# Residual update of the last output column block moved from the end of a layer into the start of the next, with matching start values for PSUM and the `x_updated` count

A Trainium2 kernel in raw Bass, reviewed for correctness before it was run.

## The reference

~~~python
import math
import jax
import jax.numpy as jnp
from jax import lax
import numpy as np
D_MODEL = 2048
BATCH = 1
SEQ = 256
DEPTH = 2
GLA_H = 4
GLA_DK = 64
GLA_DV = 128
GLA_GATE_RANK = 16
GLA_GATE_TAU = 16.0
GLA_CHUNK = 16
SSD_DINNER = 512
SSD_HD = 64
SSD_H = SSD_DINNER // SSD_HD
SSD_G = 2
SSD_N = 128
SSD_CONV = 4
SSD_CONV_DIM = SSD_DINNER + 2 * SSD_G * SSD_N
SSD_CHUNK = 64
MLA_H = 4
MLA_NOPE = 128
MLA_ROPE = 64
MLA_QK = MLA_NOPE + MLA_ROPE
MLA_V = 128
MLA_Q_LORA = 384
MLA_KV_LORA = 128
DIL_H = 4
DIL_HD = 128
DIL_CONFIGS = ((128, 1), (512, 4), (2048, 16))
DIL_MAX_W = 2048
Q_BLOCK = 128
ROPE_THETA = 10000.0
EPS = 1e-6
D_MIX = GLA_H * GLA_DV + SSD_DINNER + MLA_H * MLA_V + DIL_H * DIL_HD
IN_WIDTHS = (GLA_H * GLA_DV, SSD_DINNER, MLA_H * MLA_V, DIL_H * DIL_HD,
             GLA_H * GLA_DK, GLA_H * GLA_DK, GLA_H * GLA_DV, GLA_GATE_RANK,
             SSD_CONV_DIM, SSD_H,
             MLA_Q_LORA, MLA_KV_LORA, MLA_ROPE,
             DIL_H * DIL_HD, DIL_H * DIL_HD, DIL_H * DIL_HD)
N_IN = sum(IN_WIDTHS)
kernel_name = 'hybrid_gla_ssd_mla_dilated_parallel_heads'
def _split(u, widths):
    out, start = [], 0
    for w in widths:
        out.append(u[..., start:start + w])
        start += w
    return out
def _rmsnorm(x, g):
    xf = x.astype(jnp.float32)
    y = xf * lax.rsqrt(jnp.mean(xf * xf, axis=-1, keepdims=True) + EPS)
    return (y * g.astype(jnp.float32)).astype(x.dtype)
def _rope(x, pos):
    d = x.shape[-1]
    half = d // 2
    inv_freq = jnp.exp(-math.log(ROPE_THETA) * jnp.arange(half, dtype=jnp.float32) * (2.0 / d))
    ang = pos.astype(jnp.float32)[:, :, None] * inv_freq
    cos = jnp.cos(ang)[:, :, None, :]
    sin = jnp.sin(ang)[:, :, None, :]
    xf = x.astype(jnp.float32)
    x1, x2 = xf[..., :half], xf[..., half:]
    return jnp.concatenate([x1 * cos - x2 * sin, x2 * cos + x1 * sin], axis=-1).astype(x.dtype)
def _gla(q, k, v, log_a, norm_g):
    Bsz, S, H, DK = q.shape
    DV = v.shape[-1]
    C = GLA_CHUNK
    N = S // C
    def chunks(t):
        return t.astype(jnp.float32).reshape(Bsz, N, C, H, t.shape[-1]).transpose(0, 3, 1, 2, 4)
    qc = chunks(q) * (DK ** -0.5)
    kc = chunks(k)
    vc = chunks(v)
    bc = jnp.cumsum(chunks(log_a), axis=3)
    causal = jnp.tril(jnp.ones((C, C), bool))[:, :, None]
    diff = bc[:, :, :, :, None, :] - bc[:, :, :, None, :, :]
    decay = jnp.exp(jnp.where(causal, diff, -jnp.inf))
    attn = jnp.einsum('bhnid,bhnjd,bhnijd->bhnij', qc, kc, decay)
    o_intra = jnp.einsum('bhnij,bhnjv->bhniv', attn, vc)
    b_last = bc[:, :, :, -1, :]
    upd = jnp.einsum('bhncd,bhncv->bhndv', kc * jnp.exp(b_last[:, :, :, None, :] - bc), vc)
    def step(state, inp):
        dec, u = inp
        return state * dec[..., None] + u, state
    init = jnp.zeros((Bsz, H, DK, DV), jnp.float32)
    _, s_before = lax.scan(step, init, (jnp.moveaxis(jnp.exp(b_last), 2, 0), jnp.moveaxis(upd, 2, 0)))
    s_before = jnp.moveaxis(s_before, 0, 2)
    o_inter = jnp.einsum('bhncd,bhndv->bhncv', qc * jnp.exp(bc), s_before)
    o = (o_intra + o_inter).transpose(0, 2, 3, 1, 4).reshape(Bsz, S, H, DV)
    return _rmsnorm(o, norm_g).reshape(Bsz, S, H * DV)
def _segsum(x):
    T = x.shape[-1]
    xe = jnp.broadcast_to(x[..., :, None], x.shape + (T,))
    xe = jnp.where(jnp.tril(jnp.ones((T, T), bool), -1), xe, 0.0)
    ss = jnp.cumsum(xe, axis=-2)
    return jnp.where(jnp.tril(jnp.ones((T, T), bool)), ss, -jnp.inf)
def _ssd_scan(X, A, Bm, Cm):
    b, s, h, p = X.shape
    n = Bm.shape[-1]
    L = SSD_CHUNK
    c = s // L
    Xc = X.reshape(b, c, L, h, p)
    Bc = Bm.reshape(b, c, L, h, n)
    Cc = Cm.reshape(b, c, L, h, n)
    Ac = A.reshape(b, c, L, h).transpose(0, 3, 1, 2)
    A_cs = jnp.cumsum(Ac, axis=-1)
    Lm = jnp.exp(_segsum(Ac))
    y_diag = jnp.einsum('bclhn,bcshn,bhcls,bcshp->bclhp', Cc, Bc, Lm, Xc)
    decay_states = jnp.exp(A_cs[..., -1:] - A_cs)
    states = jnp.einsum('bclhn,bhcl,bclhp->bchpn', Bc, decay_states, Xc)
    def step(st, inp):
        dec, s_new = inp
        return st * dec[:, :, None, None] + s_new, st
    init = jnp.zeros((b, h, p, n), jnp.float32)
    _, prev = lax.scan(step, init, (jnp.moveaxis(jnp.exp(A_cs[..., -1]), 2, 0), jnp.moveaxis(states, 1, 0)))
    prev = jnp.moveaxis(prev, 0, 1)
    y_off = jnp.einsum('bclhn,bchpn,bhcl->bclhp', Cc, prev, jnp.exp(A_cs))
    return (y_diag + y_off).reshape(b, s, h, p)
def _ssd_mixer(xbc, dt_raw, z, conv_w, conv_b, dt_bias, A_log, D, norm_g):
    Bsz, S, _ = xbc.shape
    xpad = jnp.pad(xbc.astype(jnp.float32), ((0, 0), (SSD_CONV - 1, 0), (0, 0)))
    conv = jnp.broadcast_to(conv_b.astype(jnp.float32), (Bsz, S, SSD_CONV_DIM))
    for j in range(SSD_CONV):
        conv = conv + xpad[:, j:j + S, :] * conv_w[j].astype(jnp.float32)
    xbc = jax.nn.silu(conv)
    xs, Bm, Cm = _split(xbc, (SSD_DINNER, SSD_G * SSD_N, SSD_G * SSD_N))
    xs = xs.reshape(Bsz, S, SSD_H, SSD_HD)
    Bm = jnp.repeat(Bm.reshape(Bsz, S, SSD_G, SSD_N), SSD_H // SSD_G, axis=2)
    Cm = jnp.repeat(Cm.reshape(Bsz, S, SSD_G, SSD_N), SSD_H // SSD_G, axis=2)
    dt = jax.nn.softplus(dt_raw.astype(jnp.float32) + dt_bias.astype(jnp.float32))
    A = -jnp.exp(A_log.astype(jnp.float32))
    y = _ssd_scan(xs * dt[..., None], dt * A, Bm, Cm) + xs * D.astype(jnp.float32)[:, None]
    y = y.reshape(Bsz, S, SSD_DINNER) * jax.nn.silu(z.astype(jnp.float32))
    y = _rmsnorm(y.reshape(Bsz, S, SSD_G, SSD_DINNER // SSD_G), norm_g.reshape(SSD_G, SSD_DINNER // SSD_G))
    return y.reshape(Bsz, S, SSD_DINNER)
def _causal_attention(q, k, v):
    Bsz, S, H, dq = q.shape
    nb = S // Q_BLOCK
    scale = dq ** -0.5
    qb = q.reshape(Bsz, nb, Q_BLOCK, H, dq).transpose(1, 0, 2, 3, 4)
    kpos = jnp.arange(S)
    def one(args):
        qi, i = args
        s = jnp.einsum('bqhd,bkhd->bhqk', qi, k, preferred_element_type=jnp.float32) * scale
        qpos = i * Q_BLOCK + jnp.arange(Q_BLOCK)
        s = jnp.where(kpos[None, :] <= qpos[:, None], s, -jnp.inf)
        p = jax.nn.softmax(s, axis=-1)
        return jnp.einsum('bhqk,bkhd->bqhd', p.astype(v.dtype), v)
    o = lax.map(one, (qb, jnp.arange(nb)))
    return o.transpose(1, 0, 2, 3, 4).reshape(Bsz, S, H, v.shape[-1])
def _mla(c_q, c_kv, k_rope, positions, q_norm_g, kv_norm_g, w_uq, w_ukv, q_head_g, k_head_g):
    Bsz, S, _ = c_q.shape
    q = (_rmsnorm(c_q, q_norm_g) @ w_uq).reshape(Bsz, S, MLA_H, MLA_QK)
    kv = (_rmsnorm(c_kv, kv_norm_g) @ w_ukv).reshape(Bsz, S, MLA_H, MLA_NOPE + MLA_V)
    k_nope, v = kv[..., :MLA_NOPE], kv[..., MLA_NOPE:]
    k_r = jnp.broadcast_to(k_rope[:, :, None, :], (Bsz, S, MLA_H, MLA_ROPE))
    k = _rmsnorm(jnp.concatenate([k_nope, k_r], axis=-1), k_head_g)
    q = _rmsnorm(q, q_head_g)
    q = jnp.concatenate([q[..., :MLA_NOPE], _rope(q[..., MLA_NOPE:], positions)], axis=-1)
    k = jnp.concatenate([k[..., :MLA_NOPE], _rope(k[..., MLA_NOPE:], positions)], axis=-1)
    return _causal_attention(q, k, v).reshape(Bsz, S, MLA_H * MLA_V)
def _dilated_attention(q, k, v):
    Bsz, S, H, Dh = q.shape
    nb = S // Q_BLOCK
    scale = Dh ** -0.5
    pad = ((0, 0), (DIL_MAX_W, 0), (0, 0), (0, 0))
    kp = jnp.pad(k, pad)
    vp = jnp.pad(v, pad)
    qb = q.reshape(Bsz, nb, Q_BLOCK, H, Dh).transpose(1, 0, 2, 3, 4)
    rows = np.arange(Q_BLOCK)
    def one(args):
        qi, i = args
        t0 = i * Q_BLOCK
        scores, vals, sizes = [], [], []
        for (w, d) in DIL_CONFIGS:
            taps = np.arange(w // d + 1)
            idx = rows[:, None] + w - taps[None, :] * d
            start = t0 + DIL_MAX_W - w
            ks = lax.dynamic_slice_in_dim(kp, start, Q_BLOCK + w, axis=1)
            vs = lax.dynamic_slice_in_dim(vp, start, Q_BLOCK + w, axis=1)
            kg = jnp.take(ks, idx, axis=1)
            s = jnp.einsum('bqhd,bqjhd->bhqj', qi, kg, preferred_element_type=jnp.float32) * scale
            valid = (t0 + rows[:, None] - taps[None, :] * d) >= 0
            scores.append(jnp.where(valid, s, -jnp.inf))
            vals.append(jnp.take(vs, idx, axis=1))
            sizes.append(taps.shape[0])
        p = jax.nn.softmax(jnp.concatenate(scores, axis=-1), axis=-1)
        out = None
        for p_c, v_c in zip(_split(p, sizes), vals):
            o_c = jnp.einsum('bhqj,bqjhd->bqhd', p_c.astype(v_c.dtype), v_c)
            out = o_c if out is None else out + o_c
        return out
    o = lax.map(one, (qb, jnp.arange(nb)))
    return o.transpose(1, 0, 2, 3, 4).reshape(Bsz, S, H * Dh)
def setup_inputs(seed: int = 0) -> dict:
    key = jax.random.key(seed)
    ks = jax.random.split(key, 24)
    def nrm(k, shape, scale):
        return jax.random.normal(k, shape, jnp.float32) * scale
    def gain(k, n):
        return 1.0 + nrm(k, (DEPTH, n), 0.02)
    x = nrm(ks[0], (BATCH, SEQ, D_MODEL), 1.0)
    offs = jax.random.randint(ks[1], (BATCH, 1), 0, SEQ, dtype=jnp.int32)
    positions = offs + jnp.arange(SEQ, dtype=jnp.int32)[None, :]
    dt0 = jnp.exp(jax.random.uniform(ks[2], (DEPTH, SSD_H), jnp.float32, math.log(1e-3), math.log(1e-1)))
    return {
        'x': x,
        'positions': positions,
        'ln_g': gain(ks[3], D_MODEL),
        'w_in': nrm(ks[4], (DEPTH, D_MODEL, N_IN), D_MODEL ** -0.5),
        'w_out': nrm(ks[5], (DEPTH, D_MIX, D_MODEL), D_MIX ** -0.5),
        'gla_gate_w2': nrm(ks[6], (DEPTH, GLA_GATE_RANK, GLA_H * GLA_DK), GLA_GATE_RANK ** -0.5),
        'gla_gate_b': nrm(ks[7], (DEPTH, GLA_H * GLA_DK), 0.1),
        'gla_norm_g': gain(ks[8], GLA_DV),
        'ssd_conv_w': nrm(ks[9], (DEPTH, SSD_CONV, SSD_CONV_DIM), SSD_CONV ** -0.5),
        'ssd_conv_b': nrm(ks[10], (DEPTH, SSD_CONV_DIM), 0.02),
        'ssd_dt_bias': dt0 + jnp.log(-jnp.expm1(-dt0)),
        'ssd_A_log': jnp.log(jax.random.uniform(ks[11], (DEPTH, SSD_H), jnp.float32, 1.0, 16.0)),
        'ssd_D': 1.0 + nrm(ks[12], (DEPTH, SSD_H), 0.1),
        'ssd_norm_g': gain(ks[13], SSD_DINNER),
        'mla_q_norm_g': gain(ks[14], MLA_Q_LORA),
        'mla_kv_norm_g': gain(ks[15], MLA_KV_LORA),
        'mla_w_uq': nrm(ks[16], (DEPTH, MLA_Q_LORA, MLA_H * MLA_QK), MLA_Q_LORA ** -0.5),
        'mla_w_ukv': nrm(ks[17], (DEPTH, MLA_KV_LORA, MLA_H * (MLA_NOPE + MLA_V)), MLA_KV_LORA ** -0.5),
        'mla_q_head_g': gain(ks[18], MLA_QK),
        'mla_k_head_g': gain(ks[19], MLA_QK),
        'dil_q_g': gain(ks[20], DIL_HD),
        'dil_k_g': gain(ks[21], DIL_HD),
    }
def reference(x, positions, ln_g, w_in, w_out, gla_gate_w2, gla_gate_b, gla_norm_g,
              ssd_conv_w, ssd_conv_b, ssd_dt_bias, ssd_A_log, ssd_D, ssd_norm_g,
              mla_q_norm_g, mla_kv_norm_g, mla_w_uq, mla_w_ukv, mla_q_head_g, mla_k_head_g,
              dil_q_g, dil_k_g):
    Bsz, S, _ = x.shape
    for l in range(DEPTH):
        h = _rmsnorm(x, ln_g[l])
        u = h @ w_in[l]
        (g_a, g_b, g_c, g_d, a_q, a_k, a_v, a_lr, b_xbc, b_dt,
         c_q, c_kv, c_kr, d_q, d_k, d_v) = _split(u, IN_WIDTHS)
        log_a = jax.nn.log_sigmoid((a_lr @ gla_gate_w2[l] + gla_gate_b[l]).astype(jnp.float32)) / GLA_GATE_TAU
        y_a = _gla(a_q.reshape(Bsz, S, GLA_H, GLA_DK), a_k.reshape(Bsz, S, GLA_H, GLA_DK),
                   a_v.reshape(Bsz, S, GLA_H, GLA_DV), log_a.reshape(Bsz, S, GLA_H, GLA_DK),
                   gla_norm_g[l]) * jax.nn.silu(g_a)
        y_b = _ssd_mixer(b_xbc, b_dt, g_b, ssd_conv_w[l], ssd_conv_b[l], ssd_dt_bias[l],
                         ssd_A_log[l], ssd_D[l], ssd_norm_g[l])
        y_c = _mla(c_q, c_kv, c_kr, positions, mla_q_norm_g[l], mla_kv_norm_g[l], mla_w_uq[l],
                   mla_w_ukv[l], mla_q_head_g[l], mla_k_head_g[l]) * jax.nn.silu(g_c)
        dq = _rope(_rmsnorm(d_q.reshape(Bsz, S, DIL_H, DIL_HD), dil_q_g[l]), positions)
        dk = _rope(_rmsnorm(d_k.reshape(Bsz, S, DIL_H, DIL_HD), dil_k_g[l]), positions)
        y_d = _dilated_attention(dq, dk, d_v.reshape(Bsz, S, DIL_H, DIL_HD)) * jax.nn.silu(g_d)
        y = jnp.concatenate([y_a, y_b, y_c, y_d], axis=-1).astype(x.dtype)
        x = x + y @ w_out[l]
    return x
_drawn_inputs = setup_inputs
def setup_inputs(seed=0):
    import zlib
    import numpy as np
    out = dict(_drawn_inputs(seed))
    spreads = {}
    factors = {'gla_gate_b': 3.525,
     'gla_norm_g': 7.82,
     'ssd_conv_b': 3.194,
     'ssd_norm_g': 4.186,
     'mla_q_norm_g': 8.0,
     'mla_kv_norm_g': 8.0,
     'mla_q_head_g': 8.0,
     'mla_k_head_g': 8.0,
     'dil_q_g': 8.0,
     'dil_k_g': 8.0}
    for name, (base, spread) in spreads.items():
        noise = np.random.default_rng([zlib.crc32(name.encode()), seed]).standard_normal(out[name].shape)
        drawn = base * np.exp(spread * noise) if base else spread * noise
        out[name] = jnp.asarray(drawn.astype(out[name].dtype))
    for name, factor in factors.items():
        out[name] = (out[name] * factor).astype(out[name].dtype)
    return out
~~~

## The kernel before

This version passed the check below.

Parts that the change does not touch are left out, as marked.

~~~python
from contextlib import ExitStack
import numpy as np
import concourse.bass as bass
from concourse import mybir
ALU = mybir.AluOpType
ACT = mybir.ActivationFunctionType
AX = mybir.AxisListType
F32 = mybir.dt.float32
F32R = mybir.dt.float32r
U8 = mybir.dt.uint8
I32 = mybir.dt.int32
P = 128
S, D, DEPTH = 256, 2048, 2
T = S // P
KT = D // P
EPS = 1e-6
GLA_H, GLA_DK, GLA_DV, GLA_R, GLA_TAU = 4, 64, 128, 16, 16.0
SSD_DI, SSD_H, SSD_G, SSD_N, SSD_TAPS = 512, 8, 2, 128, 4
SSD_HD = SSD_DI // SSD_H
SSD_C = SSD_DI + 2 * SSD_G * SSD_N
SSD_CT = SSD_C // P
MLA_H, MLA_NOPE, MLA_ROPE, MLA_V, MLA_QL, MLA_KVL = 4, 128, 64, 128, 384, 128
MLA_QK = MLA_NOPE + MLA_ROPE
DIL_H, DIL_HD = 4, 128
DIL_CONFIGS = ((128, 1), (512, 4), (2048, 16))
N_GATE = 2048
CONV_W = DEPTH * KT
CONV_B = CONV_W + DEPTH * SSD_TAPS * SSD_CT
ROWS = CONV_B + DEPTH * SSD_CT
N_IN = 6232
GA, GB, GC, GD = range(4)
WIDTHS = (("aq", 256), ("ak", 256), ("av", 512), ("alr", GLA_R), ("xbc", SSD_C), ("dt", SSD_H), ("cq", MLA_QL),
# ... lines 33 to 37 left out
N_U = _at
assert N_GATE + N_U == N_IN
WB = 512
NARROW = 278
BLOCKS = [("u", N_GATE + c, WB) for c in (0, 1024, 512, 1536, 2048, 2560)]
BLOCKS += [("u", N_GATE + 3072 + i * NARROW, NARROW) for i in range(4)]
assert 3072 + 4 * NARROW == N_U
GATE_ORDER = (GB, GA, GC, GD)
GATE_BLOCK = {}
# ... lines 47 to 49 left out
N_INB = len(BLOCKS)
OUT_BLOCK = {}
# ... lines 52 to 54 left out
UK = 2
UPB = KT // UK
UNITS = len(BLOCKS) * UPB
U_OUT = N_INB * UPB
RAW, SPLIT = 4, 4
assert UNITS % RAW == 0 and UNITS % SPLIT == 0
LEVELS = (64, 32, 16, 8, 4, 2, 1)
NEG = -1e30
C_ID, C_TRI, C_ONE, C_TRI2 = 0, 128, 256, 384
C_CZ, C_CM = 512, 640
C_DA = 768
C_DM = 1024
C_FR = 1280
NC = C_FR + DIL_HD // 2
# ... lines 69 to 88 left out
PE_AT = {"gla qk": 10, "gla lr": 19, "gla z": 21, "gla G": 23}
# ... lines 90 to 97 left out
LAST_READER = {"gla qk": ("act", "gla k"), "gla lr": ("act", "gla lr"), "gla z": ("dve", "gla la"), "gla G": ("act", "gla G"),
# ... lines 99 to 111 left out
JOBS = list(PE_AT)
X_NEXT = {UNITS - 6: 0, UNITS - 4: 1}
EVAC_AT = {(b + 1) * UPB + 2: b for b in range(N_INB)}
ORDER = {"pe": [], "act": [], "dve": [], "pool": []}
COUNTING = [True]
def build(nc, x_d, pos_d, ln_g, w_in, w_out, gla_w2, gla_b, gla_ng, conv_w, conv_b, dt_bias, A_log, D_d, ssd_ng,
          q_ng, kv_ng, w_uq, w_ukv, q_hg, k_hg, dq_g, dk_g, consts_d, masks_d, out_d):
    ctx = ExitStack()
    with ctx:
        def sb(name, shape, dt=F32):
            return ctx.enter_context(nc.sbuf_tensor(name, shape, dt))
        def sem(name):
            return ctx.enter_context(nc.semaphore(name))
        x = sb("x", [P, T, D])
        raw = sb("raw", [P, RAW, UK, WB])
        w_hi = sb("w_hi", [P, SPLIT, UK, WB], F32R)
        w_lo = sb("w_lo", [P, SPLIT, UK, WB], F32R)
        a_hi = sb("a_hi", [P, KT, S], F32R)
        a_lo = sb("a_lo", [P, KT, S], F32R)
        u = sb("u", [P, T, N_U])
        o = sb("o", [P, 4, T, WB])
        cst = sb("cst", [P, NC])
        lmask = sb("lmask", [P, 1 + len(LEVELS), P], U8)
        angle = sb("angle", [P, 2 * T * DIL_HD // 2])
        sc = sb("sincos", [P, 2, T, DIL_HD // 2])
# ... lines 137 to 142 left out
        NB = {"gla_ng": 128, "ssd_ng": 512, "q_ng": 384, "kv_ng": 128, "q_hg": 192, "k_hg": 192, "dq_g": 128, "dk_g": 128,
# ... lines 144 to 178 left out
        GT = two(A(0, 512), 2)
# ... lines 180 to 188 left out
        M = [two(A(a, 1536), 4) for a in (6168, 1536)]
# ... lines 190 to 219 left out
        acc_ps = ctx.enter_context(nc.psum_tensor("gemm", [P, 2, T, WB], F32))
        pair = ctx.enter_context(nc.psum_tensor("pairs", [P, 2, 2, 512], F32))
        ident_in, rows_in, small_in, gate_in, params_in, out_written = (
            sem(k) for k in ("ident_in", "rows_in", "small_in", "gate_in", "params_in", "out_written"))
        x_in = [sem(f"x_in_{c}") for c in range(D // WB)]
        paced, setup_chain = sem("paced"), sem("setup_chain")
        x_updated = sem("x_updated")
        x_turned, x_gained, x_hi, x_lo = sem("x_turned"), sem("x_gained"), sem("x_hi"), sem("x_lo")
        weights_in = [sem(f"weights_in_{i}") for i in range(RAW)]
        hi_done, split_done, unit_used, block_done = sem("hi_done"), sem("split_done"), sem("unit_used"), sem("block_done")
        stage = {e: sem(f"{e}_stages") for e in ORDER}
        setup = {e: sem(f"{e}_setup") for e in ORDER}
        seen = {e: [] for e in ORDER}
        def signal(e, name):
            if COUNTING[0]:
                ORDER[e].append(name)
            else:
                assert ORDER[e][len(seen[e])] == name, (e, name, ORDER[e][len(seen[e])])
            seen[e].append(name)
            return stage[e], 1
        def reached(e, l):
            def f(name):
                n = ORDER[e].index(name) if name in ORDER[e] else 0
                if not COUNTING[0]:
                    assert name in ORDER[e], name
                return stage[e], l * len(ORDER[e]) + n + 1
            return f
        block = ctx.enter_context(nc.Block())
        def weights(l, b, k0):
            kind, c0, w = BLOCKS[b]
            m = w_out if kind == "out" else w_in
            return m[l].rearrange("(k p) n -> p k n", p=P)[:, k0:k0 + UK, c0:c0 + w]
        def x_load(engine, c):
            engine.dma_start(x[:, :, c * WB:(c + 1) * WB],
                             x_d.rearrange("o (t p) n -> p (o t) n", p=P)[:, :, c * WB:(c + 1) * WB]).then_inc(x_in[c], 16)
        N_PARAMS = len(NB) + 2
        @block.sync
        def _(sp):
            sp.dma_start(cst[:, 0:P], consts_d[:, 0:P]).then_inc(ident_in, 16)
            for c in (0, 1):
                x_load(sp, c)
            with sp.Fori(0, DEPTH) as l:
                for n in range(UNITS):
                    b, k0 = n // UPB, n % UPB * UK
                    sp.wait_ge(split_done, l * UNITS + n + 1)
                    if k0 == 0 and BLOCKS[b][1] == 0:
                        sp.sem_inc(paced, 1)
                    sp.dma_start(raw[:, n % RAW, :, 0:BLOCKS[b][2]], weights(l, b, k0)).then_inc(weights_in[n % RAW], 16)
            for c in range(D // WB):
                sp.wait_ge(x_updated, 4 * DEPTH + c + 1)
                sp.dma_start(out_d.rearrange("o (t p) n -> p (o t) n", p=P)[:, :, c * WB:(c + 1) * WB],
                             x[:, :, c * WB:(c + 1) * WB]).then_inc(out_written, 16)
            sp.wait_ge(out_written, 16 * (D // WB))
        @block.gpsimd
        def _(pool):
            pool.dma_start(posi[:, :], pos_d.rearrange("o (t p) -> p (o t)", p=P), allow_slow_non_contiguous=True).then_inc(small_in, 16)
            for c in (2, 3):
                pool.wait_ge(x_in[c], 16)
                pool.sem_inc(x_updated, 3 if c == 2 else 1)
            pool.dma_start(cst[:, P:], consts_d[:, P:]).then_inc(small_in, 16)
            pool.dma_start(A(2560, 1024).bitcast(I32), masks_d).then_inc(small_in, 16)
            pool.memset(eps, EPS)
            pool.memset(minus_half, -0.5)
            pool.wait_ge(small_in, 16 * 3)
            pool.tensor_copy(lmask[:, :, :].rearrange("p a b -> p (a b)"), A(2560, 1024).bitcast(I32))
            steps = [0]
            def link(ins):
                steps[0] += 1
                ins.then_inc(setup_chain, 1)
                pool.wait_ge(setup_chain, steps[0])
            two_pi = 2 * np.pi
            c1 = 6.28125
            c2 = float(np.float32(np.round((two_pi - c1) * 2 ** 20) / 2 ** 20))
            c3 = float(two_pi - c1 - c2)
            magic = 1.5 * 2.0 ** 23
            af, kf = angle[:, :], A(2048, 256)
            tf = A(2304, 256)
            link(pool.tensor_copy(posf[:, :], posi[:, :]))
            for a in range(2):
                for t in range(T):
                    link(pool.tensor_scalar(af[:, (2 * a + t) * 64:(2 * a + t + 1) * 64], cst[:, C_FR:C_FR + 64], posf[:, t:t + 1], None, ALU.mult))
            link(pool.tensor_scalar(kf[:, 0:128], af[:, 0:128], 1 / two_pi, 0.0, ALU.mult, ALU.add))
            link(pool.tensor_scalar(kf[:, 128:256], af[:, 128:256], 1 / two_pi, 0.25, ALU.mult, ALU.add))
            link(pool.tensor_scalar(kf, kf, magic, None, ALU.add))
            link(pool.tensor_scalar(kf, kf, magic, None, ALU.subtract))
            for c in (c1, c2, c3):
                link(pool.tensor_scalar(tf, kf, c, None, ALU.mult))
                link(pool.tensor_tensor(af, af, tf, ALU.subtract))
            link(pool.tensor_scalar(af[:, 128:256], af[:, 128:256], float(np.pi / 2), None, ALU.add))
            top = float(np.float32(3.1415925))
            pool.tensor_scalar(af, af, top, -top, ALU.min, ALU.max).then_inc(setup["pool"], 1)
            with pool.Fori(0, DEPTH) as l:
                me, act = reached("pool", l), reached("act", l)
                def rsqrt(name, dst, mean):
                    n = mean.shape[-1]
                    pool.wait_ge(*act(name + " sum"))
                    pool.tensor_tensor(nv[:, 0:n], mean, eps[:, 0:n], ALU.add).then_inc(*signal("pool", name + " mean"))
                    pool.wait_ge(*me(name + " mean"))
                    pool.tensor_tensor(dst, nv[:, 0:n], minus_half[:, 0:n], ALU.pow).then_inc(*signal("pool", name))
# ... lines 319 to 336 left out
        def _(pe):
            pe.sem_inc(unit_used, SPLIT)
            pe.wait_ge(ident_in, 16)
            def xT(j, l):
                if l is None:
                    l = 0
                    pe.wait_ge(x_in[j], 16)
                else:
                    pe.wait_ge(x_updated, 4 * l + j + 1)
                if j >= 2:
                    pe.wait_ge(x_lo, 4 * l + j - 1)
# ... lines 348 to 353 left out
            for j in range(2):
                xT(j, None)
                if j == 0:
                    pe.wait_ge(rows_in, 16 * 3)
                    pe.transpose(acc_ps[:, 1, 1, 0:ROWS], prow[0:ROWS, :], ident[0:ROWS, 0:ROWS]).then_inc(setup["pe"], 1)
            with pe.Fori(0, DEPTH) as l:
                me, act, dve = reached("pe", l), reached("act", l), reached("dve", l)
                def unit(n):
                    b, k0 = n // UPB, n % UPB * UK
                    w = BLOCKS[b][2]
                    if k0 == 0 and b >= 2:
                        if b - 2 in OUT_BLOCK:
                            pe.wait_ge(x_updated, 4 * (l + 1) + OUT_BLOCK[b - 2] + 1)
                        else:
                            pe.wait_ge(*act(f"evac {b - 2}"))
                    if n == UPB:
                        pe.wait_ge(x_updated, 4 * (l + 1))
                    pe.wait_ge(split_done, l * UNITS + n + 1 + RAW)
                    if n < UPB and n % 2 == 0:
                        pe.wait_ge(x_lo, 4 * l + n // 2 + 1)
                    if U_OUT <= n < U_OUT + UPB and n % 2 == 0:
                        pe.wait_ge(*dve(f"yT {(n - U_OUT) // 2}"))
                    for j in range(UK):
                        k = k0 + j
                        for t in range(T):
                            acc_t = acc_ps[:, b % 2, t, 0:w]
                            tok = slice(t * P, (t + 1) * P)
                            hi, lo = w_hi[:, n % SPLIT, j, 0:w], w_lo[:, n % SPLIT, j, 0:w]
                            pe.matmul(acc_t, a_hi[:, k, tok], hi, start=k == 0, stop=False)
                            pe.matmul(acc_t, a_hi[:, k, tok], lo, start=False, stop=False)
                            last = pe.matmul(acc_t, a_lo[:, k, tok], hi, start=False, stop=k == KT - 1)
                    last.then_inc(unit_used, 1)
                jobs, now = [0], [0]
                def bank():
                    jobs[0] += 1
                    n = jobs[0]
# ... lines 390 to 396 left out
                def yT(j):
                    pe.wait_ge(*dve(f"y {j}"))
                    ps = bank()
                    for kk in range(4):
                        for t in range(T):
# ... lines 402 to 404 left out
                def gla_qk():
                    pe.wait_ge(*act("evac 0"))
                    ps = bank()
                    for a in range(2):
                        for p in range(2):
# ... lines 410 to 413 left out
                def gla_lr():
                    pe.wait_ge(*act("evac 1"))
                    ps = bank()
                    for t in range(T):
                        last = pe.transpose(ps[0:GLA_R, 0, t * P:(t + 1) * P], u[:, t, COL["alr"]:COL["alr"] + GLA_R], ident)
                    last.then_inc(*signal("pe", "gla lr"))
                def gla_z():
                    pe.wait_ge(*act("gla lr"))
                    pe.wait_ge(gate_in, (l + 1) * 16 * 2)
                    ps = bank()
                    for t in range(T):
                        last = pe.matmul(ps[:, 0, t * 256:(t + 1) * 256], alrT[:, t * P:(t + 1) * P], w2[:, :], start=True, stop=True)
                    last.then_inc(*signal("pe", "gla z"))
                def gla_G():
                    pe.wait_ge(*dve("gla la"))
                    ps = bank()
                    for p in range(2):
                        pe.matmul(ps[:, 0, p * S:(p + 1) * S], la[:, 0, p * P:(p + 1) * P], tri_ones, start=True, stop=False)
                        last = pe.matmul(ps[:, 0, p * S + P:(p + 1) * S], la[:, 1, p * P:(p + 1) * P], tri, start=False, stop=True)
                    last.then_inc(*signal("pe", "gla G"))
                def gla_level(n):
                    pe.wait_ge(*dve(f"gla W {n}"))
                    ps = bank()
                    W = two(Wl[n % 2], 2)
                    for p in range(2):
# ... lines 439 to 631 left out
        SC = {"mla": MLA_QK ** -0.5, "dil": DIL_HD ** -0.5}
# ... lines 633 to 637 left out
        def _(act_):
            A_ = act_.activation
            for src, row, n in ((ln_g.rearrange("l (k p) -> (l k) p", p=P), 0, CONV_W),
                                (conv_w.rearrange("l j (c p) -> (l j c) p", p=P), CONV_W, CONV_B - CONV_W),
                                (conv_b.rearrange("l (c p) -> (l c) p", p=P), CONV_B, ROWS - CONV_B)):
                act_.dma_start(prow[row:row + n, :], src).then_inc(rows_in, 16)
            act_.wait_ge(x_in[0], 16)
            for c in (2, 3):
                x_load(act_, c)
            def xT_hi(j, l, units):
                act_.wait_ge(x_gained, 4 * l + j + 1)
                act_.wait_ge(unit_used, units + SPLIT)
                A_(a_hi[:, 4 * j:4 * j + 4, :], h_full[j % 2], ACT.Copy).then_inc(x_hi, 1)
            for j in range(2):
                xT_hi(j, 0, 0)
            with act_.Fori(0, DEPTH) as l:
                pe, me, dve, pool = reached("pe", l), reached("act", l), reached("dve", l), reached("pool", l)
                def hi(n):
                    w = BLOCKS[n // UPB][2]
                    act_.wait_ge(weights_in[n % RAW], (l * (UNITS // RAW) + n // RAW + 1) * 16)
                    act_.wait_ge(unit_used, l * UNITS + n + 1)
                    A_(w_hi[:, n % SPLIT, :, 0:w], raw[:, n % RAW, :, 0:w], ACT.Copy).then_inc(hi_done, 1)
                def x_stats():
                    act_.wait_ge(x_updated, 4 * (l + 1))
                    for t in range(T):
                        last = A_(u[:, t, 0:D], x[:, t, :], ACT.Square, scale=D ** -0.5, accum_out=xss[:, t:t + 1])
                    last.then_inc(*signal("act", "x rs sum"))
                def yT(j):
                    act_.wait_ge(*pe(f"yT {j}"))
                    act_.wait_ge(unit_used, l * UNITS + (N_INB - 1) * UPB + 2 * (j + 1) + SPLIT)
                    A_(a_hi[:, 4 * j:4 * j + 4, :], pair_of(f"yT {j}").rearrange("p b (k s) -> p (b k) s", k=2), ACT.Copy).then_inc(*signal("act", f"yT {j}"))
                def evac(b):
                    kind, c0, w = BLOCKS[b]
                    act_.wait_ge(unit_used, l * UNITS + (b + 1) * UPB + SPLIT)
                    if b == 0:
                        act_.wait_ge(*pool("x rs"))
# ... lines 674 to 703 left out
                def gla_E(n):
                    B = P >> n
# ... lines 706 to 803 left out
                def probs_T(m, i):
                    act_.wait_ge(*pe(f"{m} PT {i}"))
                    A_(PT[:, :, :], pair_of(f"{m} PT {i}")[:, :, 0:384], ACT.Copy).then_inc(*signal("act", f"{m} PT {i}"))
                for n in range(UNITS):
                    hi(n)
                    if n in (3, 5):
                        xT_hi((n + 1) // 2, l, l * UNITS)
                    if n == 6:
                        x_stats()
# ... lines 813 to 887 left out
                            if n == slot(f"{m} PT {i}"):
                                probs_T(m, i)
                    if n == 94:
                        ssd_sq()
                    if n in (UNITS - 3, UNITS - 1):
                        j = (n - UNITS + 3) // 2
                        xT_hi(j, l + 1, l * UNITS + UNITS - UPB + 2 * (j + 1))
        @block.vector
        def _(v):
            v.sem_inc(split_done, RAW)
            v.memset(alrT[:, :], 1.0)
            v.wait_ge(setup["pe"], 1)
            v.tensor_copy(allp[:, :], acc_ps[:, 1, 1, 0:ROWS]).then_inc(setup["dve"], 1)
            v.wait_ge(setup["dve"], 1)
            v.tensor_copy(lng[:, :], allp[:, 0:KT]).then_inc(setup["dve"], 1)
            v.wait_ge(setup["dve"], 2)
            def x_gain(j, l):
                v.wait_ge(x_turned, 4 * l + j + 1)
                if j >= 2:
                    v.wait_ge(x_lo, 4 * l + j - 1)
                g = lng[:, 4 * j:4 * j + 4].unsqueeze(2).to_broadcast([P, 4, S])
                v.tensor_tensor(h_full[j % 2], pair[:, j % 2].rearrange("p b (k s) -> p (b k) s", k=2), g, ALU.mult).then_inc(x_gained, 1)
            def xT_lo(j, l):
                v.wait_ge(x_gained, 4 * l + j + 1)
                v.wait_ge(x_hi, 4 * l + j + 1)
                v.tensor_tensor(a_lo[:, 4 * j:4 * j + 4, :], h_full[j % 2], a_hi[:, 4 * j:4 * j + 4, :].bitcast(F32), ALU.subtract).then_inc(x_lo, 1)
            for j in range(2):
                x_gain(j, 0)
            for j in range(2):
                xT_lo(j, 0)
            with v.Fori(0, DEPTH) as l:
                pe, act, me, pool = reached("pe", l), reached("act", l), reached("dve", l), reached("pool", l)
                TT, TS, STT = v.tensor_tensor, v.tensor_scalar, v.scalar_tensor_tensor
                sig = lambda name: signal("dve", name)
                v.memset(xc[:, :, 0:3], 0.0).then_inc(*sig("pad"))
                n_w = SSD_TAPS * SSD_CT
                v.tensor_copy(conv_par[:, 0:n_w], allp[:, bass.ds(l * n_w + CONV_W, n_w)])
                v.tensor_copy(conv_par[:, n_w:], allp[:, bass.ds(l * SSD_CT + CONV_B, SSD_CT)]).then_inc(*sig("conv par"))
                def lo(n):
                    w = BLOCKS[n // UPB][2]
                    v.wait_ge(hi_done, l * UNITS + n + 1)
                    TT(w_lo[:, n % SPLIT, :, 0:w], raw[:, n % RAW, :, 0:w], w_hi[:, n % SPLIT, :, 0:w].bitcast(F32), ALU.subtract).then_inc(split_done, 1)
                def yT(j):
                    v.wait_ge(*act(f"yT {j}"))
                    TT(a_lo[:, 4 * j:4 * j + 4, :], pair_of(f"yT {j}").rearrange("p b (k s) -> p (b k) s", k=2), a_hi[:, 4 * j:4 * j + 4, :].bitcast(F32), ALU.subtract).then_inc(*sig(f"yT {j}"))
                def x_update(b):
                    c = OUT_BLOCK[b]
                    v.wait_ge(unit_used, l * UNITS + (b + 1) * UPB + SPLIT)
                    TT(x[:, :, c * WB:(c + 1) * WB], x[:, :, c * WB:(c + 1) * WB], acc_ps[:, b % 2, :, :], ALU.add).then_inc(x_updated, 1)
                def gated(g):
                    b = [k for k in GATE_BLOCK if GATE_BLOCK[k] == g][0]
                    v.wait_ge(*act(f"evac {b}"))
                    v.wait_ge(*me({GA: "gla o", GB: "ssd y 1", GC: "mla O 1", GD: "dil O 1"}[g]))
                    TT(o[:, g], o[:, g], gate, ALU.mult).then_inc(*sig(f"gated {g}" if g == GB else f"y {g}"))
                def gla_la():
                    v.wait_ge(setup["pool"], 1)
                    v.wait_ge(*act("gla ln"))
                    STT(la, two(pair_of("gla z")[:, 0, :], 2), 0.0, lt, ALU.min, ALU.subtract).then_inc(*sig("gla la"))
                def gla_D(n):
                    B = P >> n
                    g = GT.rearrange("p a s -> p (a s)").rearrange("p (n s) -> p n s", s=2 * B)
                    ref = g[:, :, B - 1:B].to_broadcast([P, S // B, 2 * B])
                    if n == 0:
                        v.wait_ge(*act("gla G"))
                    if n >= 2:
                        v.wait_ge(*me(f"gla W {n - 2}"))
                    TT(Dl[n % 2].rearrange("p (n s) -> p n s", s=2 * B), g, ref, ALU.subtract).then_inc(*sig(f"gla D {n}"))
                def gla_W(n):
                    B = P >> n
                    h = lambda t: t.rearrange("p (n s) -> p n s", s=2 * B)
                    W, E = h(Wl[n % 2]), h(Dl[n % 2])
                    k, q = h(kT.rearrange("p a s -> p (a s)")), h(qT.rearrange("p a s -> p (a s)"))
                    v.wait_ge(*act(f"gla E {n}"))
                    if n < 2:
                        v.wait_ge(*me("gla zero 1"))
                    if n >= 2:
                        v.wait_ge(*pe(f"gla level {n - 2}"))
                    last = TT(W[:, :, 0:B], k[:, :, 0:B], E[:, :, 0:B], ALU.mult)
                    if n == 0:
                        last = TT(W[:, :, B:], q[:, :, B:], E[:, :, B:], ALU.mult)
                    else:
                        for r in range(2):
                            rows = slice(64 * r, 64 * r + 64)
                            for p in range(2):
# ... lines 972 to 976 left out
                                else:
                                    qq, ee = (m[rows, blocks, B:] for m in (q, E))
                                last = TT(to, qq, ee, ALU.mult)
                    last.then_inc(*sig(f"gla W {n}"))
                acc8 = acc.rearrange("p r t a q -> p (r t a) q")
                def gla_merge(n):
# ... lines 983 to 989 left out
                    if n < 8:
                        B = P >> n
# ... lines 992 to 1004 left out
                def ssd_dt0():
                    v.wait_ge(*act("evac 4"))
                    v.wait_ge(params_in, (l + 1) * 16 * N_PARAMS)
                    TT(two(dtv, 2), u[:, :, COL["dt"]:COL["dt"] + 8], bc["dtb"].unsqueeze(1).to_broadcast([P, 2, 8]), ALU.add).then_inc(*sig("ssd dt0"))
                def ssd_la():
                    v.wait_ge(*act("ssd ln"))
                    STT(dts, dtv, 0.0, dta, ALU.max, ALU.add).then_inc(*sig("ssd dt"))
                    v.wait_ge(*me("ssd dt"))
                    STT(two(las, 2), two(dts, 2), -1.0, eA.unsqueeze(1).to_broadcast([P, 2, 8]), ALU.mult, ALU.mult).then_inc(*sig("ssd la"))
                def conv_step(i, s):
# ... lines 1015 to 1019 left out
                    for f in range(4 * i + s % 2 * 2, 4 * i + s % 2 * 2 + 2):
                        last = STT(conv(f), xc[:, f, j:j + S], tap_weight(j, f), conv(f), ALU.mult, ALU.add)
                    last.then_inc(*sig(f"conv {i} {s}"))
                def ssd_xD():
                    v.wait_ge(*pe("ssd xs"))
                    ps = pair_of("ssd xs").rearrange("p t (h c) -> p t h c", h=8)
                    ob = o[:, GB].rearrange("p t (h c) -> p t h c", h=8)
                    TT(ob, ps, bc["D"].unsqueeze(1).unsqueeze(3).to_broadcast([P, T, 8, 64]), ALU.mult).then_inc(*sig("ssd xD"))
                def ssd_xdt():
                    v.wait_ge(*me("ssd xD"))
                    ps = pair_of("ssd xs").rearrange("p t (h c) -> p t h c", h=8)
                    TT(xdt.rearrange("p t (h c) -> p (t h) c", h=8), ps.rearrange("p t h c -> p (t h) c"), dts.unsqueeze(2).to_broadcast([P, 16, 64]), ALU.mult).then_inc(*sig("ssd xdt"))
                def ssd_CB():
                    v.wait_ge(*pe("ssd CB"))
                    mk = cst[:, C_TRI:C_TRI + 384].unsqueeze(1).to_broadcast([P, 2, 384])
                    TT(CBm, pair_of("ssd CB")[:, :, 0:384], mk, ALU.mult).then_inc(*sig("ssd CB"))
                def ssd_E(g, h):
                    if h == 0:
# ... lines 1038 to 1045 left out
                def ssd_M(g):
                    v.wait_ge(*act(f"ssd exp {g}"))
                    v.wait_ge(*me("ssd CB"))
                    TT(M[g][:, :, :], M[g][:, :, :], CBm[:, g, :].unsqueeze(1).to_broadcast([P, 4, 384]), ALU.mult).then_inc(*sig(f"ssd M {g}"))
                def ssd_y(g):
                    v.wait_ge(*pe(f"ssd Y {g}"))
                    v.wait_ge(*me("ssd xD"))
                    ob = o[:, GB, :, g * 256:(g + 1) * 256]
                    TT(ob, ob, pair_of(f"ssd Y {g}")[:, :, 0:256], ALU.add).then_inc(*sig(f"ssd y {g}"))
                def ssd_norm():
                    v.wait_ge(*pool("ssd rs"))
# ... lines 1057 to 1076 left out
                def rope_products(name, after, x1, x2, tmp, nh, hd, step):
                    v.wait_ge(*act("sincos"))
                    v.wait_ge(*me(after))
                    s, c = (sc[:, a, :, 0:64:step].unsqueeze(2).to_broadcast([P, T, nh, hd]) for a in range(2))
                    TT(tmp[0], x1, c, ALU.mult)
                    TT(tmp[1], x2, s, ALU.mult)
                    TT(tmp[2], x2, c, ALU.mult)
                    TT(tmp[3], x1, s, ALU.mult).then_inc(*sig(name + " products"))
                def rope_sums(name, y1, y2, tmp):
                    v.wait_ge(*me(name + " products"))
                    TT(y1, tmp[0], tmp[1], ALU.subtract)
                    TT(y2, tmp[2], tmp[3], ALU.add).then_inc(*sig(name))
                def smax(m, i):
                    v.wait_ge(*pe(f"{m} S {i}"))
# ... lines 1091 to 1095 left out
                    for r in range(2):
                        for t, (c0, c1) in enumerate(((0, P), (P, P + S))):
                            j = 2 * r + t
                            last = v.tensor_tensor_reduce(out=Pb[:, r, c0:c1], in0=ps[:, r, c0:c1], in1=mk[:, 2 * P - (c1 - c0):], scale=1.0,
                                                          scalar=-3e38, op0=ALU.add, op1=ALU.max, accum_out=mx[:, j:j + 1])
                    last.then_inc(*sig(f"{m} max {i}"))
                    v.wait_ge(*me(f"{m} max {i}"))
                    TS(nm, mx, -SC[m], None, ALU.mult).then_inc(*sig(f"{m} nmax {i}"))
                def taps(i):
                    v.wait_ge(*act(f"dil P {i}"))
                    for r in range(2):
                        for t, (c0, c1) in enumerate(((0, P), (P, P + S))):
                            j = 2 * r + t
                            last = v.tensor_tensor_reduce(out=Pb[:, r, c0:c1], in0=Pb[:, r, c0:c1], in1=dmul[:, 2 * P - (c1 - c0):], scale=1.0,
                                                          scalar=0.0, op0=ALU.mult, op1=ALU.add, accum_out=sm[i][:, j:j + 1])
                    last.then_inc(*sig(f"dil P {i}"))
                def out_heads(m, i):
                    if m == "dil":
                        v.wait_ge(*me(f"dil P {i}"))
                    else:
                        v.wait_ge(*act(f"mla P {i}"))
                    if (m, i) != ("mla", 0):
                        v.wait_ge(*me(f"{m} O 0" if i else "mla O 1"))
                    v.reciprocal(ri, sm[i]).then_inc(*sig(f"{m} ri {i}"))
                    v.wait_ge(*me(f"{m} ri {i}"))
                    v.wait_ge(*pe(f"{m} O {i}"))
                    ps = pair_of(f"{m} O {i}")
                    g = GC if m == "mla" else GD
                    for t in range(T):
                        for r in range(2):
                            h, j = 2 * i + r, 2 * r + t
                            last = TS(o[:, g, t, h * P:(h + 1) * P], ps[:, t, r * P:(r + 1) * P], ri[:, j:j + 1], None, ALU.mult)
                    last.then_inc(*sig(f"{m} O {i}"))
                for n in range(UNITS):
                    lo(n)
                    if n in (3, 5):
                        x_gain((n + 1) // 2, l)
                        xT_lo((n + 1) // 2, l)
                    for j in range(4):
                        if n == slot(f"yT {j}"):
                            yT(j)
                    if n % UPB == 2 and n // UPB - 1 >= N_INB:
                        x_update(n // UPB - 1)
                    if n == slot("gla z"):
                        gla_la()
                        v.memset(acc8, 0.0)
                        for i in range(2):
                            v.memset(Wl[i], 0.0)
                            v.memset(Ql[i].rearrange("p r t a s -> p (r t a s)"), 0.0).then_inc(*sig(f"gla zero {i}"))
                    if n == slot("gla G"):
                        gla_D(0)
                        gla_D(1)
                        gla_W(0)
                    for i in range(1, 8):
                        if n == PE_AT[f"gla level {i - 1}"] + 1:
                            if i < 7:
                                gla_D(i + 1)
                            gla_W(i)
                        if n == PE_AT[f"gla level {i}"] + 3:
                            gla_merge(i)
                    if n == slot("gla diag"):
                        gla_merge(8)
                    if n == 45:
                        ssd_dt0()
                    if n == 47:
                        ssd_la()
                    for i in range(2):
                        for s in range(6):
                            if n == (54, 48)[i] + s:
                                conv_step(i, s)
                    if n == slot("gla out", 4):
                        gla_norm()
                    if n == slot("ssd CB"):
# ... lines 1169 to 1200 left out
                        if n == 88 + 2 * i:
                            rope_products(f"dil rope {i}", "dil rope 0" if i else "dil n 1 1", b[:, :, :, 0:64], b[:, :, :, 64:128], dtmp, 4, 64, 1)
                        if n == 89 + 2 * i:
                            rope_sums(f"dil rope {i}", b[:, :, :, 0:64], b[:, :, :, 64:128], dtmp)
                    for m in ("mla", "dil"):
                        for i in range(2):
                            if n == slot(f"{m} S {i}"):
                                smax(m, i)
                                if m == "dil":
                                    taps(i)
                            if n == slot(f"{m} O {i}"):
                                out_heads(m, i)
                    if n == 93:
                        gated(GB)
                    if n == 96:
                        ssd_norm()
                    if n == 99:
                        gated(GA)
                    if n == 107:
                        gated(GC)
                    if n == 115:
                        gated(GD)
                    if n == 128:
                        v.wait_ge(x_lo, 4 * (l + 1))
                        v.tensor_copy(lng[:, :], allp[:, bass.ds(l * KT + KT, KT)]).then_inc(*sig("ln gain"))
                        v.wait_ge(*me("ln gain"))
                    if n in (UNITS - 3, UNITS - 1):
                        j = (n - UNITS + 3) // 2
                        x_gain(j, l + 1)
                        xT_lo(j, l + 1)
                x_update(len(BLOCKS) - 1)
_INS = ["x", "positions", "ln_g", "w_in", "w_out", "gla_gate_w2", "gla_gate_b", "gla_norm_g", "ssd_conv_w", "ssd_conv_b",
        "ssd_dt_bias", "ssd_A_log", "ssd_D", "ssd_norm_g", "mla_q_norm_g", "mla_kv_norm_g", "mla_w_uq", "mla_w_ukv",
        "mla_q_head_g", "mla_k_head_g", "dil_q_g", "dil_k_g"]
_OUTS = [((1, S, D), "float32")]
def kernel(**inputs):
    import concourse.bacc as _bacc
    from concourse.bass_utils import run_bass_kernel_spmd as _run
    consts, masks = tables()
    given = {n: np.ascontiguousarray(inputs[n]) for n in _INS} | {"consts": consts, "masks": masks}
    for counting in (True, False):
        COUNTING[0] = counting
        if counting:
            for e in ORDER:
                ORDER[e].clear()
        nc = _bacc.Bacc("TRN2", target_bir_lowering=False, num_devices=1)
        arrays, args = {}, []
        for name, a in given.items():
            arrays[f"in_{name}_dram"] = a
            args.append(nc.dram_tensor(f"in_{name}_dram", a.shape, mybir.dt.from_np(a.dtype), kind="ExternalInput").ap())
        for i, (shape, dtype) in enumerate(_OUTS):
            args.append(nc.dram_tensor(f"out_{i}_dram", shape, mybir.dt.from_np(np.dtype(dtype)), kind="ExternalOutput").ap())
        build(nc, *args)
    r = _run(nc, [arrays], core_ids=[0])
    return r.results[0]["out_0_dram"]
~~~

## The change

The vector engine used to end each layer by waiting for the tensor engine's last output block before it could split the next layer's first weights. The change defers that update of column block 3 to unit 1 of the next layer, so that weight splitting carries on while the last matmuls finish. The first trip adds a zeroed accumulator, which keeps the loop body uniform, and one further update after the loop finishes the last layer. Pool supplies three initial counts of `x_updated` for the loaded columns, and the vector engine supplies the fourth.

~~~diff
--- before.py
+++ after.py
@@ -272,11 +272,11 @@
             sp.wait_ge(out_written, 16 * (D // WB))
         @block.gpsimd
         def _(pool):
             pool.dma_start(posi[:, :], pos_d.rearrange("o (t p) -> p (o t)", p=P), allow_slow_non_contiguous=True).then_inc(small_in, 16)
-            for c in (2, 3):
+            for c in range(3):
                 pool.wait_ge(x_in[c], 16)
-                pool.sem_inc(x_updated, 3 if c == 2 else 1)
+                pool.sem_inc(x_updated, 1)
             pool.dma_start(cst[:, P:], consts_d[:, P:]).then_inc(small_in, 16)
             pool.dma_start(A(2560, 1024).bitcast(I32), masks_d).then_inc(small_in, 16)
             pool.memset(eps, EPS)
             pool.memset(minus_half, -0.5)
@@ -914,8 +914,13 @@
             for j in range(2):
                 x_gain(j, 0)
             for j in range(2):
                 xT_lo(j, 0)
+            v.memset(acc_ps[:, 1], 0.0)
+            def x_update(c, bank, units):
+                v.wait_ge(unit_used, units + SPLIT)
+                part = x[:, :, c * WB:(c + 1) * WB]
+                v.tensor_tensor(part, part, acc_ps[:, bank], ALU.add).then_inc(x_updated, 1)
             with v.Fori(0, DEPTH) as l:
                 pe, act, me, pool = reached("pe", l), reached("act", l), reached("dve", l), reached("pool", l)
                 TT, TS, STT = v.tensor_tensor, v.tensor_scalar, v.scalar_tensor_tensor
                 sig = lambda name: signal("dve", name)
@@ -929,12 +934,8 @@
                     TT(w_lo[:, n % SPLIT, :, 0:w], raw[:, n % RAW, :, 0:w], w_hi[:, n % SPLIT, :, 0:w].bitcast(F32), ALU.subtract).then_inc(split_done, 1)
                 def yT(j):
                     v.wait_ge(*act(f"yT {j}"))
                     TT(a_lo[:, 4 * j:4 * j + 4, :], pair_of(f"yT {j}").rearrange("p b (k s) -> p (b k) s", k=2), a_hi[:, 4 * j:4 * j + 4, :].bitcast(F32), ALU.subtract).then_inc(*sig(f"yT {j}"))
-                def x_update(b):
-                    c = OUT_BLOCK[b]
-                    v.wait_ge(unit_used, l * UNITS + (b + 1) * UPB + SPLIT)
-                    TT(x[:, :, c * WB:(c + 1) * WB], x[:, :, c * WB:(c + 1) * WB], acc_ps[:, b % 2, :, :], ALU.add).then_inc(x_updated, 1)
                 def gated(g):
                     b = [k for k in GATE_BLOCK if GATE_BLOCK[k] == g][0]
                     v.wait_ge(*act(f"evac {b}"))
                     v.wait_ge(*me({GA: "gla o", GB: "ssd y 1", GC: "mla O 1", GD: "dil O 1"}[g]))
@@ -1133,10 +1134,14 @@
                         xT_lo((n + 1) // 2, l)
                     for j in range(4):
                         if n == slot(f"yT {j}"):
                             yT(j)
-                    if n % UPB == 2 and n // UPB - 1 >= N_INB:
-                        x_update(n // UPB - 1)
+                    if n == 1:
+                        v.wait_ge(x_in[3], 16)
+                        x_update(3, 1, l * UNITS)
+                    if n % UPB == 2 and n // UPB - 1 in OUT_BLOCK:
+                        b = n // UPB - 1
+                        x_update(OUT_BLOCK[b], b % 2, l * UNITS + (b + 1) * UPB)
                     if n == slot("gla z"):
                         gla_la()
                         v.memset(acc8, 0.0)
                         for i in range(2):
@@ -1227,9 +1232,9 @@
                     if n in (UNITS - 3, UNITS - 1):
                         j = (n - UNITS + 3) // 2
                         x_gain(j, l + 1)
                         xT_lo(j, l + 1)
-                x_update(len(BLOCKS) - 1)
+            x_update(3, 1, DEPTH * UNITS)
 _INS = ["x", "positions", "ln_g", "w_in", "w_out", "gla_gate_w2", "gla_gate_b", "gla_norm_g", "ssd_conv_w", "ssd_conv_b",
         "ssd_dt_bias", "ssd_A_log", "ssd_D", "ssd_norm_g", "mla_q_norm_g", "mla_kv_norm_g", "mla_w_uq", "mla_w_ukv",
         "mla_q_head_g", "mla_k_head_g", "dil_q_g", "dil_k_g"]
 _OUTS = [((1, S, D), "float32")]
~~~

## The check

The check is the build for the chip, then a run in the instruction-level simulator with its race detector on. The run must end, and the outputs must be finite and agree with the reference within bounds. The ways it can end:

A. it passes
B. a data race: two accesses to the same memory (SBUF, PSUM or DRAM) that nothing orders, a PSUM bank conflict among them
C. a semaphore race: a wait that different increments can meet, or an increment or clear that is not ordered with a wait and can change what the wait sees
D. deadlock or hang: instructions wait on each other for ever, whether the build finds the cycle, the simulator stops, or the run times out
E. NaN or inf turns up in an output or on the way
F. wrong values: finite, but they differ from the reference by more than the check allows
G. a read of memory that was never written or still holds another tile's data, or an access out of bounds
H. the build refuses the kernel: no space, an operand or instruction that the hardware rules do not allow, or a check of the builder such as low-precision accumulation
I. the chip stops the program with an error

## The review, before the run

**Sizes.** There are 14 input blocks and 4 output blocks, with `UPB` = 8, so `UNITS` = 144. Output blocks 14 to 17 end at units 119, 127, 135 and 143. Block 17 uses bank pair 1, which matches `x_update(3, 1, ...)`, assuming `OUT_BLOCK` maps 14..17 to columns 0..3.

**Totals of `x_updated`.** Pool gives 3 and the vector engine gives the fourth at layer 0, unit 1. Units 122, 130 and 138 give 5, 6 and 7, and layer 1 unit 1 gives 8. Then come 9, 10, 11, and 12 after the loop. The store waits for 9 to 12, so the totals are right.

**Deadlock.** The deferred update waits for `unit_used >= l*UNITS + SPLIT`, that is, every unit of the earlier layer. Unit 143 needs only its own `lo(143)`. At unit 1 the vector engine has needed only `hi(0)` and `hi(1)`, before the `x_gain` of units 3 and 5. No cycle appears.

**Reuse of bank pair 1.** The next matmul there is unit 8, guarded by `if n == UPB: pe.wait_ge(x_updated, 4 * (l + 1))`. That value now includes the deferred add. Block 0 uses bank pair 0, whose update at unit 138 precedes the `x_lo` that unit 0 waits for. Safe.

**Readers of column 3.** `x_stats` waits for `4 * (l + 1)` and the transpose of chunk 3 for `4 * l + 4`. Both follow the add. The load is covered by `v.wait_ge(x_in[3], 16)`.

**Numerics and initialisation.** Adding 0.0 leaves finite x unchanged. The memset covers all 1024 words of the pair and is a legal fp32 PSUM write. The earlier use of `acc_ps[:, 1, 1, 0:ROWS]` is over, because `allp` was waited for.

**First doubtful place: the zero fill.** `v.memset(acc_ps[:, 1], 0.0)` carries no `then_inc`. The first `x_update(3, 1, 0)` reads the same bytes on the same engine.

- The waits in between are `hi_done >= 1`, `hi_done >= 2`, `x_in[3] >= 16` and `unit_used >= 4`.
- `hi(0)` and `hi(1)` depend on weights admitted by the initial `split_done` of 4, and on the initial `unit_used` of 4. ACT's prologue depends on `x_gained`, raised before the memset.
- `unit_used >= 4` is met by `pe.sem_inc(unit_used, SPLIT)` at the start.

No visible chain leads from the memset's completion back to the vector engine. Only program order stands between the write and the read. The Trainium skill's VectorE page says that order alone does not make a same-engine read-after-write safe. On silicon the intervening operations probably hide it, but a detector that asks for a completion wait will not accept that.

The rest of this kernel respects the rule. `gla zero 1` is signalled and waited for, `ssd dt` is waited for before its next use, and Pool links each dependent step.

**Second doubtful place: who supplies count 3.** Before, Pool alone raised the value to 3 and then 4, in order. Now Pool adds one each for chunks 0, 1 and 2, while the vector engine adds one after `x_in[3]`.

Nothing orders the vector engine's increment after Pool's third. In layer 0 the transpose of chunk 2 waits for `x_updated >= 3`. Pool's first two increments plus the vector engine's can meet it before Pool's third. ACT issues chunks 2 and 3 together. In simulated time Pool very likely comes first, so values should be right, but the ambiguity is real. Later layers are free of it, since every further increment comes from the vector engine.

**Least trust.** The unsignalled memset before the first deferred add deserves the least. The memory read comes before that instruction's own semaphore increment, so a memory race would probably be reported before the semaphore one.

A 0.15, B 0.44, C 0.34, D 0.02, E 0.01, F 0.02, G 0.01, H 0.01, I 0.00

Forecast: B.

## The result

The version failed with a data race.

~~~text
RaceCondition: Single-core race (core 0)
READ(gemm) without proper synchronization with prior op WRITE(gemm) which is DVE instruction #8, but this READ is only synchronized with DVE instructions through #5.
Prior Instruction I-5616 : DVE Memset out=[dt.float32@gemm_set+1024:[[2048, 128], [1, 1024]]] mode=Const constant=0 
Current Instruction I-5655 : DVE TensorTensor wait:S[unit_used]>=R[DVE_tmp_5652] out=[dt.float32@x_set+1536:[[4096, 128], [2048, 2], [1, 512]]] in=[dt.float32@x_set+1536:[[4096, 128], [2048, 2], [1, 512]], dt.float32@gemm_set+1024:[[2048, 128], [1, 1024]]] op=AluOpType.add  update:S[x_updated]++1
~~~

## The repair

A later version passed the same check. Against the failing version:

~~~diff
--- before.py
+++ after.py
@@ -267,21 +267,19 @@
                     sp.dma_start(raw[:, n % RAW, :, 0:BLOCKS[b][2]], weights(l, b, k0)).then_inc(weights_in[n % RAW], 16)
             for c in range(D // WB):
                 sp.wait_ge(x_updated, 4 * DEPTH + c + 1)
                 sp.dma_start(out_d.rearrange("o (t p) n -> p (o t) n", p=P)[:, :, c * WB:(c + 1) * WB],
                              x[:, :, c * WB:(c + 1) * WB]).then_inc(out_written, 16)
             sp.wait_ge(out_written, 16 * (D // WB))
         @block.gpsimd
         def _(pool):
             pool.dma_start(posi[:, :], pos_d.rearrange("o (t p) -> p (o t)", p=P), allow_slow_non_contiguous=True).then_inc(small_in, 16)
-            for c in range(3):
-                pool.wait_ge(x_in[c], 16)
-                pool.sem_inc(x_updated, 1)
+            pool.wait_ge(x_in[3], 16)
             pool.dma_start(cst[:, P:], consts_d[:, P:]).then_inc(small_in, 16)
             pool.dma_start(A(2560, 1024).bitcast(I32), masks_d).then_inc(small_in, 16)
             pool.memset(eps, EPS)
             pool.memset(minus_half, -0.5)
             pool.wait_ge(small_in, 16 * 3)
             pool.tensor_copy(lmask[:, :, :].rearrange("p a b -> p (a b)"), A(2560, 1024).bitcast(I32))
             steps = [0]
             def link(ins):
                 steps[0] += 1
@@ -909,19 +907,22 @@
                 v.tensor_tensor(h_full[j % 2], pair[:, j % 2].rearrange("p b (k s) -> p (b k) s", k=2), g, ALU.mult).then_inc(x_gained, 1)
             def xT_lo(j, l):
                 v.wait_ge(x_gained, 4 * l + j + 1)
                 v.wait_ge(x_hi, 4 * l + j + 1)
                 v.tensor_tensor(a_lo[:, 4 * j:4 * j + 4, :], h_full[j % 2], a_hi[:, 4 * j:4 * j + 4, :].bitcast(F32), ALU.subtract).then_inc(x_lo, 1)
             for j in range(2):
                 x_gain(j, 0)
             for j in range(2):
                 xT_lo(j, 0)
-            v.memset(acc_ps[:, 1], 0.0)
+            for c in range(3):
+                v.wait_ge(x_in[c], 16)
+            v.sem_inc(x_updated, 3)
+            v.memset(acc_ps[:, 1], 0.0).then_inc(setup["dve"], 1)
             def x_update(c, bank, units):
                 v.wait_ge(unit_used, units + SPLIT)
                 part = x[:, :, c * WB:(c + 1) * WB]
                 v.tensor_tensor(part, part, acc_ps[:, bank], ALU.add).then_inc(x_updated, 1)
             with v.Fori(0, DEPTH) as l:
                 pe, act, me, pool = reached("pe", l), reached("act", l), reached("dve", l), reached("pool", l)
                 TT, TS, STT = v.tensor_tensor, v.tensor_scalar, v.scalar_tensor_tensor
                 sig = lambda name: signal("dve", name)
                 v.memset(xc[:, :, 0:3], 0.0).then_inc(*sig("pad"))
@@ -1131,18 +1132,19 @@
                     lo(n)
                     if n in (3, 5):
                         x_gain((n + 1) // 2, l)
                         xT_lo((n + 1) // 2, l)
                     for j in range(4):
                         if n == slot(f"yT {j}"):
                             yT(j)
                     if n == 1:
                         v.wait_ge(x_in[3], 16)
+                        v.wait_ge(setup["dve"], 3)
                         x_update(3, 1, l * UNITS)
                     if n % UPB == 2 and n // UPB - 1 in OUT_BLOCK:
                         b = n // UPB - 1
                         x_update(OUT_BLOCK[b], b % 2, l * UNITS + (b + 1) * UPB)
                     if n == slot("gla z"):
                         gla_la()
                         v.memset(acc8, 0.0)
                         for i in range(2):
                             v.memset(Wl[i], 0.0)
~~~

## Which parts matter

Each of these was run through the same check:

- only the part of the repair at lines 276 to 278 (from `for c in range(3):`) of the failing version: failed with a data race, as before
- only the part of the repair at lines 918 to 918 (from `v.memset(acc_ps[:, 1], 0.0)`) of the failing version: failed with a data race, as before
- only the part of the repair at lines 1140 to 1140 (from `x_update(3, 1, l * UNITS)`) of the failing version: deadlocked ("DeadlockException: Deadlock detected! / simulate(): machine quiescent with 6 timeline(s) still parked — deadlock: /   core 0 I-1295: parked on SemWait { wait: SyncWait { sync_type: semaphore, id: 126, ant_name: Some("act_stages"), wait_mode: sem_ge_reg, wait_value: None, wait_reg: Some("Pool_tmp_1292") }, receive_overhead_ns: 35 }")
- the repair without its part at lines 276 to 278 (from `for c in range(3):`) of the failing version: failed with a data race ("RaceCondition: Single-core race (core 0) / WRITE(x) without proper synchronization with prior op READ(x) that updates out_written to 64, but this WRITE only waited on out_written >= 0. The prior op is SDMA packets on HWDGE queue of SP (qSPDynamicHW) engines 0,1,2,3,4,5,6,7,8,9,10,11,12,13,14,15 (#294 on engine 0). / Prior Instruction I-1225 :  SP DMACopy wait:S[x_updated]>=12 out=[dt.float32@out_0_dram_set+1536:[[2048, 128], [262144, 2], [1, 512]]] in=[dt.float32@x_set+1536:[[4096, 128], [2048, 2], [1, 512]]] queue=qSPDynamicHW mode=Copy oob_is_err=True ")
- the repair without its part at lines 918 to 918 (from `v.memset(acc_ps[:, 1], 0.0)`) of the failing version: deadlocked ("DeadlockException: Deadlock detected! / simulate(): machine quiescent with 6 timeline(s) still parked — deadlock: /   core 0 I-1290: parked on SemWait { wait: SyncWait { sync_type: semaphore, id: 126, ant_name: Some("act_stages"), wait_mode: sem_ge_reg, wait_value: None, wait_reg: Some("Pool_tmp_1287") }, receive_overhead_ns: 35 }")
- the repair without its part at lines 1140 to 1140 (from `x_update(3, 1, l * UNITS)`) of the failing version: failed with a data race, as before

## Why

**The fault.** The change adds `v.memset(acc_ps[:, 1], 0.0)` with no `then_inc`. At `n == 1` of the first trip, `x_update(3, 1, l * UNITS)` reads the same bank pair on the same engine. No wait between them depends on the memset's completion.

**The numbers in the message.** The vector engine's prologue gives this count:

- `v.memset(alrT[:, :], 1.0)` is #1, the `allp` copy #2 and the `lng` copy #3.
- The two `x_gain` calls are #4 and #5.
- The two `xT_lo` calls are #6 and #7, and the new memset is #8.

The tool names the write as DVE #8 and the read as ordered only through #5, which is the second `x_gain`.

The waits before the read explain the #5. The vector engine's own second `xT_lo` waits for `x_gained >= 2`, and #5 supplies that. `lo(0)` and `lo(1)` wait for `hi_done`, which ACT raises after its prologue, whose second `xT_hi` waits for the same count, so they reach no further.

The other waits add nothing:

- The first four weight loads are admitted by `v.sem_inc(split_done, RAW)`, at the start of the vector stream.
- With `l` = 0 the update waits for `unit_used >= 4`, which `pe.sem_inc(unit_used, SPLIT)` meets at the start.
- `x_in[3]` comes from a DMA.

The later deferred updates read matmul results and wait for real unit counts, so the gap belongs to the zero fill alone.

**What removes it.** Two lines act together:

- `v.memset(acc_ps[:, 1], 0.0).then_inc(setup["dve"], 1)` makes the third increment of that semaphore.
- `v.wait_ge(setup["dve"], 3)` stands just before the read.

This is a cure, because the read now follows the memset's completion. The signalling part alone, and the repair without the wait, each still ended in a data race.

The wait alone deadlocked. In code order, the prologue raises `setup["dve"]` twice and the waiter at `n == 1` asks for 3. No increment exists to release it. ACT can then get no further than `xT_hi` at `n == 3`, whose `x_gain` the vector engine issues later. The Pool wait on `act_stages` in the message is downstream of that. The repair without the signalling part lacks the same increment and deadlocked too; that run also lacks the start value of `x_updated`, which sits in the same part.

**The `x_updated` lines.** Pool's three increments are replaced by vector waits on `x_in[0]` to `x_in[2]` and `v.sem_inc(x_updated, 3)`. The Pool edit alone did not remove the race.

The full repair still needs it, because its own new `sem_inc` would otherwise double the start value. Without the Pool edit the count starts at 6 instead of 3. It then reaches 7, 8, 9 and 10 in layer 0, and 11 at unit 1 of layer 1. It reaches 12 at that layer's first output update.

The last store waits for 12, so it may read column 3 before the final add, which is the race on `x` that the run reported. That run also shows the memset race gone with only the other two parts present.

**Not settled.** The one run that fixes the memset and leaves the failing version's one-by-one `x_updated` increments in Pool also adds `v.sem_inc(x_updated, 3)`, so its counts are not the failing version's. Whether the failing version's mix of Pool and vector increments would itself be rejected is therefore unknown. A smaller repair for the reported message would be the `then_inc` and the wait alone, without the `sem_inc` (not run). It would leave the mixed increments in place.

## On a chip

The unsignalled zero fill probably does no harm on a chip as written. The Trainium skill's VectorE page measures stale same-engine reads when nothing lies between the two operations, and reports that one intervening vector operation removed them. The printed code puts several in between (the `xc` memset, two copies, `lo(0)` and `lo(1)`), but no run on a chip was shown for this kernel.

The review's second doubt is separate. The vector increment can bring `x_updated` to 3 and release the transpose of chunk 2 before Pool's third increment.

## The review in hindsight

The review named the cause and chose the right letter. The deciding step was to list every wait between the memset and the read ("`hi_done >= 1`, `hi_done >= 2`, `x_in[3] >= 16` and `unit_used >= 4`") and trace each to its source. Its remark that ACT's prologue depends on `x_gained`, "raised before the memset", agrees with the tool's "through #5", though the vector engine's own wait in the second `xT_lo` already gives that bound. It also saw that the initial `sem_inc` meets `unit_used >= 4`, so that wait proves nothing on the first trip.

The second suspicion, two engines raising `x_updated`, was neither confirmed nor refuted. The repair put all increments on the vector engine, which removes the mix. The run without the Pool edit mixed both engines and reported only the later race on `x`, but its counts differ from the failing version's.

## What to carry to other kernels

When a first trip is made uniform by a zero-filled buffer, give the fill a completion signal and wait for it before the first read, even on the same engine. Check that the wait already in the loop is not met on trip zero by a start-up increment, as `unit_used >= 4` was here. Add the increment and the wait together, because the wait alone deadlocked and the increment alone left the race. When a counter's start value moves to another engine, remove the old increments in the same edit and recount against every waiter, checking which increments can meet each wait.
